# A change to a kernel

A Trainium2 kernel in Tile for eight cores. Each change is traced through the code before it is run; then its result is given, and at the end why.

## The inputs

From the reference program:

~~~python
D_MODEL = 2048
BATCH = 1
SEQ = 512
DEPTH = 1
CHUNK = 64
W_A = D_MODEL // 2
W_B = D_MODEL // 2
D_MIX = W_A + W_B
H_A = 8
D_K = W_A // H_A
D_V = W_A // H_A
CONV_WIDTH = 31
N_IN = 4 * W_A + 3 * W_B
EPS = 1e-6
LB_FLOOR = 1e-30
kernel_name = "hgrn2_conformer_hybrid_trunk"
_drawn_inputs = setup_float32
def setup_float32(seed: int = 0) -> dict:
    key = jax.random.key(0)
    ks = jax.random.split(key, 12)
    f32 = jnp.float32
    x = jax.random.normal(ks[0], (BATCH, SEQ, D_MODEL), f32)
    pre_norm_g = 1.0 + 0.05 * jax.random.normal(ks[1], (DEPTH, D_MODEL), f32)
    post_norm_g = 1.0 + 0.05 * jax.random.normal(ks[2], (DEPTH, D_MODEL), f32)
    w_in = jax.random.normal(ks[3], (DEPTH, D_MODEL, N_IN), f32) * D_MODEL ** -0.5
    lb_logits = 0.5 * jax.random.normal(ks[4], (DEPTH, W_A), f32)
    hg_norm_g = 1.0 + 0.05 * jax.random.normal(ks[5], (DEPTH, D_V), f32)
    dw_kernel = jax.random.normal(ks[6], (DEPTH, CONV_WIDTH, W_B), f32) * CONV_WIDTH ** -0.5
    dw_bias = 0.02 * jax.random.normal(ks[7], (DEPTH, W_B), f32)
    conv_ln_g = 1.0 + 0.05 * jax.random.normal(ks[8], (DEPTH, W_B), f32)
    conv_ln_b = 0.02 * jax.random.normal(ks[9], (DEPTH, W_B), f32)
    w_out = jax.random.normal(ks[10], (DEPTH, D_MIX, D_MODEL), f32) * D_MIX ** -0.5
    return {"x": x, "pre_norm_g": pre_norm_g, "post_norm_g": post_norm_g, "w_in": w_in,
            "lb_logits": lb_logits, "hg_norm_g": hg_norm_g, "dw_kernel": dw_kernel,
            "dw_bias": dw_bias, "conv_ln_g": conv_ln_g, "conv_ln_b": conv_ln_b, "w_out": w_out}
def setup_float32(seed=0):
    import zlib
    import numpy as np
    out = dict(_drawn_inputs(seed))
    spreads = {}
    factors = {'dw_bias': 3.836, 'conv_ln_g': 2.777, 'conv_ln_b': 7.651}
    for name, (base, spread) in spreads.items():
        noise = np.random.default_rng([zlib.crc32(name.encode()), seed]).standard_normal(out[name].shape)
        drawn = base * np.exp(spread * noise) if base else spread * noise
        out[name] = __import__('jax').numpy.asarray(drawn.astype(out[name].dtype))
    for name, factor in factors.items():
        out[name] = (out[name] * factor).astype(out[name].dtype)
    return out
def setup_inputs():
    return {k: jnp.asarray(v).astype(jnp.bfloat16) for k, v in setup_float32(0).items()}
~~~

## The kernel

This version passes the check below.

~~~python
import numpy as np
import ml_dtypes
import concourse.bass as bass
import concourse.tile as tile
from concourse import mybir
from concourse.libnrt import CoreAddress, get_dma_mask_from_physical
from concourse.replica_groups import logical_to_physical_core_id
F32 = mybir.dt.float32
BF = mybir.dt.bfloat16
U16 = mybir.dt.uint16
ALU = mybir.AluOpType
ACT = mybir.ActivationFunctionType
AX = mybir.AxisListType
P = 128
T = 512
D = 2048
KT = D // P
NTT = T // P
DS = D // 8
TAPS = 31
EPS = 1e-6
LB_FLOOR = 1e-30
CL = 192
LEVELS = [1, 2, 4, 8, 16, 32, 64]
GROUPS = [list(range(8))]
G_Q, G_F, G_V, G_GA, G_U, G_UG, G_GB = range(7)
R_LB, R_HG, R_DB, R_LG, R_LBI, R_DW, R_ALL = 0, 1, 2, 3, 4, 5, 36
NTB = 8
AW = T + 4 * (NTB - 1)
def input_shard_spec():
    ax = ("core_a", "core_b", "hbm")
    return {
        "lb_logits": (None, ax),
        "dw_kernel": (None, None, ax),
        "dw_bias": (None, ax),
        "conv_ln_g": (None, ax),
        "conv_ln_b": (None, ax),
        "post_norm_g": (None, ax),
        "w_out": (None, None, ax),
    }
C_MASK, C_ONE2, C_I4, C_ALL = 0, 448, 456, 488
def _const_tables():
    s = np.arange(P)[:, None]
    masks = []
    for m in LEVELS:
        nb = P // (2 * m)
        t = np.concatenate([np.arange(j * 2 * m + m, j * 2 * m + 2 * m) for j in range(nb)])[None, :]
        masks.append(((s // (2 * m)) == (t // (2 * m))) & ((s % (2 * m)) < m))
    masks = np.concatenate(masks, axis=1).astype(np.float32)
    one2 = np.zeros((P, 8), np.float32)
    one2[:, 0] = 1.0
    one2[:, 3] = 1.0
    one2[:, 4] = 1.0 / P
    i4 = np.tile(np.eye(32, dtype=np.float32), (4, 1))
    cb = np.concatenate([masks, one2, i4], axis=1).astype(ml_dtypes.bfloat16)
    return cb
def kernel(tc: tile.TileContext, ins: dict, outs: list) -> None:
    nc = tc.nc
    out = outs[0]
    x = ins["x"][0]
    w_in = ins["w_in"][0]
    w_out = ins["w_out"][0]
    pid = nc.partition_id()
    cb_np = _const_tables()
    cb_d = nc.inline_tensor(cb_np, name="cbtab")
    ET = mybir.EngineType
    from contextlib import ExitStack
    with ExitStack() as es:
        const = es.enter_context(tc.sbuf_pool(name="const", bufs=1))
        big = es.enter_context(tc.sbuf_pool(name="big", bufs=1))
        wk = es.enter_context(tc.sbuf_pool(name="wk", bufs=2))
        pp = es.enter_context(tc.psum_pool(name="pp", bufs=1))
        pt = es.enter_context(tc.psum_pool(name="pt", bufs=3))
        py = es.enter_context(tc.psum_pool(name="py", bufs=4))
        es.enter_context(tc.manual_schedule(
            engines={ET.PE, ET.DVE, ET.Activation, ET.Pool, ET.SP}))
        V, A, G, PE = nc.vector, nc.scalar, nc.gpsimd, nc.tensor
        wg = {g: big.tile([P, KT, P], BF, name=f"w{g}") for g in range(7)}
        wo = big.tile([P, KT, DS], BF, name="wo")
        ident_t = const.tile([P, P], BF, name="ident")
        ident = ident_t[:]
        gvec = const.tile([KT, P], BF, name="gvec")
        vec = const.tile([R_ALL, P], BF, name="vec")
        cb = const.tile([P, C_ALL], BF, name="cb")
        gpost = const.tile([P, DS], BF, name="gpost")
        def load_w(g, k0_=0, k1_=KT):
            nc.sync.dma_start(
                out=wg[g][:, k0_:k1_, :],
                in_=w_in[k0_ * P:k1_ * P, bass.ds(pid * P + g * 1024, P)].rearrange("(k p) n -> p k n", p=P))
        xf = big.tile([P, NTT, D], BF, name="xf")
        def xs(i):
            return xf[:, i, bass.ds(pid * DS, DS)]
        def load_x(h0, h1):
            nc.sync.dma_start(out=xf[:, :, h0 * DS:h1 * DS], in_=x[:, h0 * DS:h1 * DS].rearrange("(i p) n -> p i n", p=P))
        for h in range(3):
            load_x(h, h + 1)
        for c in range(4):
            if c < 3:
                load_w(G_F, 4 * c, 4 * c + 4)
            for h in ((3, 4), (5, 6), (7,), ())[c]:
                load_x(h, h + 1)
        load_w(G_F, 12, 14)
        load_w(G_F, 14, 16)
        load_w(G_UG, 0, 4)
        load_w(G_UG, 4, 8)
        nc.sync.dma_start(out=cb[:], in_=cb_d[:, :])
        load_w(G_UG, 8, 12)
        load_w(G_UG, 12, 16)
        A.dma_start(out=gvec[:], in_=ins["pre_norm_g"].rearrange("a (k p) -> (a k) p", p=P))
        A.preload_act_table_set("sigmoid_and_others")
        def load_rest():
            for k in range(0, KT, 4):
                load_w(G_U, k, k + 4)
            for g in (G_Q, G_V, G_GA, G_GB):
                load_w(g)
            nc.sync.dma_start(out=wo[:], in_=w_out.rearrange("(k p) n -> p k n", p=P))
            nc.sync.dma_start(out=gpost[:], in_=ins["post_norm_g"][:, :].to_broadcast([P, DS]))
        ones = const.tile([P, P], BF, name="ones")
        V.memset(ones[:], 1.0)
        G.affine_select(ident, ones[:], [[1, P]], ALU.is_equal, 0.0, base=0, channel_multiplier=-1)
        G.dma_start(out=vec[R_LB:R_LB + 1, :], in_=ins["lb_logits"][:, :])
        G.dma_start(out=vec[R_DW:R_DW + TAPS, :], in_=ins["dw_kernel"][0])
        G.dma_start(out=vec[R_HG:R_HG + 1, :], in_=ins["hg_norm_g"][:, :])
        G.dma_start(out=vec[R_LBI:R_LBI + 1, :], in_=ins["conv_ln_b"][:, :])
        G.dma_start(out=vec[R_DB:R_DB + 1, :], in_=ins["dw_bias"][:, :])
        G.dma_start(out=vec[R_LG:R_LG + 1, :], in_=ins["conv_ln_g"][:, :])
        negh = const.tile([P, 4], F32, name="negh")
        G.memset(negh[:], -0.5)
        epst = const.tile([P, 1], F32, name="epst")
        G.memset(epst[:], EPS)
        euler = const.tile([P, 1], F32, name="euler")
        G.memset(euler[:], float(np.e))
        wps = pp.tile([P, T], F32, name="wps", tag="pp")
        for r in range(23):
            PE.matmul(wps[:, 0:P], lhsT=ones[:], rhs=ones[:], start=True, stop=True)
        hTk = [big.tile([P, T], BF, name=f"hT{k}") for k in range(KT)]
        ssall = big.tile([P, 8, NTT], F32, name="ssall")
        shall = big.tile([P, 8, 2 * NTT], F32, name="shall")
        mxa = [big.tile([P, 8, n], BF, name=f"mxa{h}") for h, n in enumerate((256, P, P))]
        mxb = [big.tile([P, 8, 256], BF, name=f"mxb{h}") for h in range(2)]
        ssq = [big.tile([P, 8, 1 + i // 3], F32, name=f"ssq{i}") for i in range(NTT)]
        fin = [big.tile([P, 8, DS], BF, name=f"fin{i}") for i in range(NTT)]
        cc = es.enter_context(tc.collective(
            replica_groups=GROUPS, shared_outs=[t[:] for t in [ssall, shall] + mxa + mxb + ssq + fin], sems=21))
        sem_i = [0]
        def gather(dst, src, pattern):
            s_ = cc.sems[sem_i[0]]
            sem_i[0] += 1
            inc = cc.remote_dma_broadcast_einops(dst[:], src, remote_sem=s_, repeat=pattern)
            cc.wait_inc(s_, inc, acquire=[dst[:]])
        gt = const.tile([P, KT], F32, name="gt")
        vt = const.tile([P, R_ALL], F32, name="vt")
        vtb = const.tile([P, TAPS], BF, name="vtb")
        lbt = const.tile([P, 6], F32, name="lbt")
        lg = vt[:, R_LB:R_LB + 1]
        oml = lbt[:, 4:5]
        lbf = lbt[:, 5:6]
        kbs = [big.tile([P, T], BF, name=f"kb{li}") for li in range(7)]
        st = wk.tile([P, NTT], F32, name="st", bufs=1)
        rs = wk.tile([P, NTT], F32, name="rs", bufs=1)
        rv = wk.tile([P, NTT], F32, name="rv", bufs=1)
        def hT(k):
            return hTk[k][:]
        def clear_kb(lo, hi):
            for li in range(lo, hi):
                G.memset(kbs[li][:], 0.0)
        apad = big.tile([P, AW + 4], BF, name="apad")
        G.memset(apad[:, 0:TAPS - 1], 0.0)
        G.memset(apad[:, T + TAPS - 1:], 0.0)
        wsh = const.tile([P, 4, NTB], BF, name="wsh")
        G.memset(wsh[:], 0.0)
        clear_kb(0, 7)
        fps = py.tile([P, T], F32, name="fps", tag="py")
        js = wk.tile([P, NTT, DS], BF, name="js", bufs=1)
        def pair_in(h):
            tps = []
            for k in (2 * h, 2 * h + 1):
                pool, tag = ((pt, "pt"), (pp, "pp"))[k % 4 == 3]
                ps = pool.tile([P, T], BF, name="tp", tag=tag)
                for i in range(NTT):
                    PE.transpose(ps[:, i * P:(i + 1) * P], xf[:, i, k * P:(k + 1) * P], ident)
                tps.append(ps)
            if h == 0:
                gps = py.tile([P, KT], BF, name="gps", tag="py")
                PE.transpose(gps[:], gvec[:], ident_t[0:KT, 0:KT])
                V.tensor_copy(gt[:], gps[:])
            for k, ps in zip((2 * h, 2 * h + 1), tps):
                if k % 2 == (h == 7):
                    V.tensor_scalar(hTk[k][:], ps[:], gt[:, k:k + 1], None, ALU.mult)
                else:
                    A.mul(hTk[k][:], ps[:], gt[:, k:k + 1])
        def pair_f(h):
            for k in (2 * h, 2 * h + 1) if h < 7 else (14, 15):
                PE.matmul(fps[:], lhsT=wg[G_F][:, k, :], rhs=hT(k), start=(k == 0), stop=(k == KT - 1))
        def squares():
            for i in range(NTT):
                if i % 2 == 0:
                    A.activation(js[:, i, :], xs(i), ACT.Square, accum_out=st[:, i:i + 1])
                else:
                    V.scalar_tensor_tensor(js[:, i, :], xs(i), 1.0, xs(i), ALU.mult, ALU.mult,
                                           accum_out=st[:, i:i + 1])
            gather(ssall, st[:], "R p f -> S p R f")
            G.memset(wg[G_U][:, :, 0:1], 0.0)
            load_rest()
        erep = const.tile([P, 4, 4, 32], BF, name="erep")
        def constants1():
            vps = pt.tile([P, R_ALL], BF, name="vps", tag="pt")
            PE.transpose(vps[:], vec[:], ident_t[0:R_ALL, 0:R_ALL])
            V.tensor_copy(vt[:], vps[:])
            V.tensor_copy(vtb[:], vps[:, R_DW:R_ALL])
            V.tensor_tensor(out=lbt[:, 0:1], in0=lg, in1=lg, op=ALU.max)
            V.tensor_tensor(out=lbt[:, 0:1], in0=lg, in1=lbt[:, 0:1], op=ALU.subtract)
            G.tensor_tensor(out=lbt[:, 1:2], in0=euler[:], in1=lbt[:, 0:1], op=ALU.pow)
            V.tensor_copy(erep[:], ident.rearrange("p (g c) -> p g c", g=4).unsqueeze(2).to_broadcast([P, 4, 4, 32]))
        def constants2():
            tps = pt.tile([P, 4, TAPS], F32, name="tps", tag="pt")
            for g in range(4):
                PE.matmul(tps[:, g, :], lhsT=erep[:, g, :, :].rearrange("p j c -> p (j c)"),
                          rhs=vtb[:], start=True, stop=True)
            for j in range(4):
                nb = len(range(j, TAPS, 4))
                V.tensor_copy(wsh[32 * j:32 * j + 32, :, 0:nb], tps[32 * j:32 * j + 32, :, j::4])
            V.reciprocal(lbt[:, 2:3], lbt[:, 1:2])
            V.tensor_tensor(out=lbt[:, 1:2], in0=lbt[:, 1:2], in1=lbt[:, 2:3], op=ALU.mult)
            V.tensor_tensor(out=lbt[:, 3:4], in0=lbt[:, 1:2], in1=lbt[:, 1:2], op=ALU.subtract)
            V.tensor_scalar(oml, lbt[:, 3:4], -1.0, 1.0, ALU.mult, ALU.add)
            V.tensor_scalar(lbf, lbt[:, 3:4], LB_FLOOR, None, ALU.max)
        pair_in(0)
        pair_in(1)
        pair_in(2)
        for h in range(6):
            pair_f(h)
            if h == 1:
                constants1()
            if h % 2:
                for q in ((3, 4), (5, 6), (7,))[h // 2]:
                    pair_in(q)
        squares()
        maskx = big.tile([P, 7, NTT, 64], BF, name="maskx")
        A.copy(maskx[:], cb[:, C_MASK:C_MASK + 448].rearrange("p (l j) -> p l j", l=7)
                      .unsqueeze(2).to_broadcast([P, 7, NTT, 64]))
        pair_f(6)
        pair_f(7)
        def project(g, pool, tag):
            ps = pool.tile([P, T], F32, name="pj", tag=tag)
            for k in range(KT):
                PE.matmul(ps[:], lhsT=wg[g][:, k, :], rhs=hT(k), start=(k == 0), stop=(k == KT - 1))
            return ps
        V.tensor_reduce(rv[:], ssall[:].rearrange("p r f -> p f r"), axis=AX.X, op=ALU.add)
        V.tensor_scalar(rv[:], rv[:], 1.0 / D, EPS, ALU.mult, ALU.add)
        G.tensor_tensor(out=rs[:], in0=rv[:], in1=negh[:], op=ALU.pow)
        dgr = wk.tile([P, NTT, P], BF, name="dgr", bufs=1)
        for i in range(NTT):
            V.tensor_scalar(dgr[:, i, :], ident, rs[:, i:i + 1], None, ALU.mult)
        constants2()
        ugps = py.tile([P, T], F32, name="ugps", tag="py")
        for k in range(14):
            PE.matmul(ugps[:], lhsT=wg[G_UG][:, k, :], rhs=hT(k), start=(k == 0), stop=False)
        rps = pt.tile([P, T], F32, name="rps", tag="pt")
        for i in range(NTT):
            PE.matmul(rps[:, i * P:(i + 1) * P], lhsT=ones[:], rhs=dgr[:, i, :], start=True, stop=True)
        rsb = wk.tile([P, T], F32, name="rsb", bufs=1)
        V.tensor_copy(rsb[:], rps[:])
        zf = wk.tile([P, T], F32, name="zf", bufs=1)
        wd = big.tile([P, 4, NTB, 32], BF, name="wd")
        for g in range(4):
            G.tensor_tensor(
                out=wd[:, g, :, :], in0=cb[:, C_I4:C_I4 + 32].unsqueeze(1).to_broadcast([P, NTB, 32]),
                in1=wsh[:, g, :].unsqueeze(2).to_broadcast([P, NTB, 32]), op=ALU.mult)
        sf = wk.tile([P, T], F32, name="sf", bufs=1)
        snf = wk.tile([P, T], F32, name="snf", bufs=1)
        Km = wk.tile([P, T], F32, name="Km", bufs=1)
        f = wk.tile([P, T], F32, name="f", bufs=1)
        k0 = wk.tile([P, T], BF, name="k0", bufs=1)
        for k in range(14, KT):
            PE.matmul(ugps[:], lhsT=wg[G_UG][:, k, :], rhs=hT(k), start=False, stop=(k == KT - 1))
        sug = wk.tile([P, T], F32, name="sug", bufs=1)
        tots = [f]
        def key_level(li):
            m = LEVELS[li]
            nb = T // (2 * m)
            tv = tots[-1][:].rearrange("p (b two) -> p b two", two=2)
            kv = Km[:].rearrange("p (b two m) -> p b two m", two=2, m=m)
            kbv = kbs[li][:].rearrange("p (b two m) -> p b two m", two=2, m=m)
            G.tensor_copy(kbv[:, :, 0, :], kv[:, :, 0, :])
            ntot = wk.tile([P, nb], F32, name=f"tot{li}", bufs=1)
            V.tensor_tensor(out=ntot[:], in0=tv[:, :, 0], in1=tv[:, :, 1], op=ALU.mult)
            V.tensor_tensor(out=kv[:, :, 0, :], in0=kv[:, :, 0, :],
                            in1=tv[:, :, 1:2].to_broadcast([P, nb, m]), op=ALU.mult)
            tots.append(ntot)
        V.tensor_tensor(out=zf[:], in0=fps[:], in1=rsb[:], op=ALU.mult)
        A.activation(snf[:], zf[:], ACT.Sigmoid, scale=-1.0)
        A.activation(sf[:], zf[:], ACT.Sigmoid)
        V.tensor_tensor(out=sug[:], in0=ugps[:], in1=rsb[:], op=ALU.mult)
        A.activation(sug[:], sug[:], ACT.Sigmoid)
        V.tensor_scalar(Km[:], snf[:], oml, None, ALU.mult)
        V.tensor_scalar(f[:], sf[:], oml, lbf, ALU.mult, ALU.add)
        A.copy(k0[:], Km[:])
        key_level(0)
        V.tensor_tensor(out=sug[:], in0=sug[:], in1=rsb[:], op=ALU.mult)
        key_level(1)
        ps = project(G_U, pp, "pp")
        V.tensor_tensor(out=apad[:, TAPS - 1:T + TAPS - 1], in0=ps[:], in1=sug[:], op=ALU.mult)
        key_level(2)
        acv = big.tile([P, 4, AW], BF, name="acv")
        for j in range(4):
            for g in range(4):
                o_, i_ = acv[32 * j:32 * j + 32, g, :], apad[32 * g:32 * g + 32, j:j + AW]
                if g == 3:
                    A.copy(o_, i_)
                elif g == 2:
                    G.tensor_copy(o_, i_)
                else:
                    V.tensor_copy(o_, i_)
        key_level(3)
        qps = project(G_Q, py, "py")
        cps = py.tile([P, T], F32, name="cps", tag="py")
        for b in range(NTB):
            for g in range(4):
                PE.matmul(cps[32 * g:32 * g + 32, :], lhsT=wd[:, g, b, :], rhs=acv[:, g, 4 * b:4 * b + T],
                          start=(b == 0), stop=(b == NTB - 1))
        scale = float(P) ** -0.5
        q0 = wk.tile([P, T], BF, name="q0", bufs=1)
        Qm = wk.tile([P, T], F32, name="Qm", bufs=1)
        V.scalar_tensor_tensor(q0[:], qps[:], scale, rsb[:], ALU.mult, ALU.mult)
        V.tensor_tensor(out=Qm[:], in0=q0[:], in1=f[:], op=ALU.mult)
        key_level(4)
        yb = big.tile([P, T], BF, name="yb")
        ysq = wk.tile([P, T], BF, name="ysq", bufs=1)
        shl = big.tile([P, 2, NTT], F32, name="shl")
        S = big.tile([P, T], BF, name="S")
        vps4 = pp.tile([P, NTT, P], F32, name="vps4", tag="pp")
        def values(n0, n1):
            for n in range(n0, n1):
                i, k = divmod(n, KT)
                PE.matmul(vps4[:, i, :], lhsT=hT(k)[:, i * P:(i + 1) * P], rhs=wg[G_V][:, k, :],
                          start=(k == 0), stop=(k == KT - 1))
        def merge(li, lps):
            m = LEVELS[li]
            sv = S[:].rearrange("p (b two m) -> p b two m", two=2, m=m)
            mk = maskx[:, li, :, :].rearrange("p c j -> p (c j)").bitcast(U16).rearrange("p (b m) -> p b m", m=m)
            V.copy_predicated(sv[:, :, 1, :], mk,
                              lps[:].rearrange("p c j -> p (c j)").rearrange("p (b m) -> p b m", m=m))
        gbps = py.tile([P, T], F32, name="gbps", tag="py")
        def gate(ps, g, k0_, k1_):
            for k in range(k0_, k1_):
                PE.matmul(ps[:], lhsT=wg[g][:, k, :], rhs=hT(k), start=(k == 0), stop=(k == KT - 1))
        def fill(li):
            values(min(16 * li, 64), min(16 * li + 16, 64))
            gate(gbps, G_GB, *((0, 0), (0, 0), (0, 0), (0, 0), (0, 5), (5, 10), (10, 15))[li])
        kf = wk.tile([P, T], BF, name="kf", bufs=1)
        qf = wk.tile([P, T], BF, name="qf", bufs=1)
        vsb = big.tile([P, NTT, P], BF, name="vsb")
        kn = wk.tile([P, 3, P], BF, name="kn", bufs=1)
        ybt = wk.tile([P, NTT, P], BF, name="ybt", bufs=1)
        st1 = wk.tile([P, 3, P], F32, name="st1", bufs=1)
        stb = wk.tile([P, 3, P], BF, name="stb", bufs=1)
        lv = wk.tile([P, 6, NTT], F32, name="lv", bufs=1)
        ynt = wk.tile([P, NTT, P], BF, name="ynt", bufs=1)
        yn = wk.tile([P, T], BF, name="yn", bufs=1)
        sy = wk.tile([P, T], BF, name="sy", bufs=1)
        prev = None
        for li, m in enumerate(LEVELS):
            nb = T // (2 * m)
            qv = Qm[:].rearrange("p (b two m) -> p b two m", two=2, m=m)
            tv = tots[li][:].rearrange("p (b two) -> p b two", two=2)
            qb = wk.tile([P, T // 2], BF, name=f"qb{li}", bufs=1)
            A.copy(qb[:].rearrange("p (b m) -> p b m", m=m), qv[:, :, 1, :])
            if li == 0:
                A.activation(yb[:], cps[:], ACT.Identity, bias=vt[:, R_DB:R_DB + 1])
            if li == 1:
                A.activation(ysq[:], cps[:], ACT.Square, bias=vt[:, R_DB:R_DB + 1])
            V.tensor_tensor(out=qv[:, :, 1, :], in0=qv[:, :, 1, :],
                            in1=tv[:, :, 0:1].to_broadcast([P, nb, m]), op=ALU.mult)
            if li == 1:
                V.tensor_tensor(out=S[:].rearrange("p (c t) -> p c t", c=NTT), in0=dps[:],
                                in1=ident.unsqueeze(1).to_broadcast([P, NTT, P]), op=ALU.mult)
            if prev is not None:
                merge(li - 1, prev)
            if li < 2:
                key_level(5 + li)
            if li == 2:
                G.tensor_copy(kf[:], Km[:])
            fill(li)
            if li == 0:
                dps = pt.tile([P, NTT, P], F32, name="dps", tag="pt")
                for c in range(NTT):
                    PE.matmul(dps[:, c, :], lhsT=k0[:, c * P:(c + 1) * P], rhs=q0[:, c * P:(c + 1) * P],
                              start=True, stop=True)
            if li == 6:
                A.copy(stb[:], st1[:])
                ynp = pt.tile([P, NTT, P], BF, name="ynp", tag="pt")
                for i in range(NTT):
                    PE.transpose(ynp[:, i, :], ynt[:, i, :], ident)
                gate(gbps, G_GB, 15, 16)
            lps = pt.tile([P, NTT, 64], F32, name="lps", tag="pt")
            for c in range(NTT):
                PE.matmul(lps[:, c, :], lhsT=kbs[li][:, c * P:(c + 1) * P],
                          rhs=qb[:, c * 64:(c + 1) * 64], start=True, stop=True)
            prev = lps
            if li == 1:
                sps = pt.tile([P, 2, NTT], F32, name="sps", tag="pt")
                for u, src in enumerate((yb, ysq)):
                    for i in range(NTT):
                        PE.matmul(sps[:, u, i:i + 1], lhsT=src[:, i * P:(i + 1) * P], rhs=cb[:, C_ONE2:C_ONE2 + 1],
                                  start=True, stop=True)
                A.copy(shl[:], sps[:])
                gather(shall, shl[:].rearrange("p a b -> p (a b)"), "R p f -> S p R f")
            if li == 2:
                ytp = pt.tile([P, NTT, P], BF, name="ytp", tag="pt")
                for i in range(NTT):
                    PE.transpose(ytp[:, i, :], yb[:, i * P:(i + 1) * P], ident)
                A.copy(ybt[:], ytp[:])
            if li == 3:
                kn_ps = pt.tile([P, 3, P], BF, name="kn_ps", tag="pt")
                for c in range(3):
                    PE.transpose(kn_ps[:, c, :], kf[:, c * P:(c + 1) * P], ident)
                A.copy(kn[:], kn_ps[:])
            if li == 3:
                lvs = lv[:, 0:2, :].rearrange("p a b -> p (a b)")
                V.tensor_reduce(lvs, shall[:].rearrange("p r f -> p f r"), axis=AX.X, op=ALU.add)
                V.tensor_scalar(lv[:, 0, :], lv[:, 0, :], -1.0 / 1024, None, ALU.mult)
                V.tensor_scalar(lv[:, 1, :], lv[:, 1, :], 1.0 / 1024, None, ALU.mult)
                V.tensor_tensor(out=lv[:, 2, :], in0=lv[:, 0, :], in1=lv[:, 0, :], op=ALU.mult)
                V.tensor_tensor(out=lv[:, 2, :], in0=lv[:, 1, :], in1=lv[:, 2, :], op=ALU.subtract)
                V.tensor_scalar(lv[:, 2, :], lv[:, 2, :], 0.0, EPS, ALU.max, ALU.add)
                G.tensor_tensor(out=lv[:, 3, :], in0=lv[:, 2, :], in1=negh[:], op=ALU.pow)
                G.tensor_tensor(out=lv[:, 4, :], in0=lv[:, 0, :], in1=lv[:, 3, :], op=ALU.mult)
            if li == 4:
                V.tensor_tensor(out=vsb[:], in0=vps4[:], in1=rs[:].unsqueeze(2).to_broadcast([P, NTT, P]), op=ALU.mult)
            if li == 5:
                ups = pt.tile([P, 3, P], F32, name="ups", tag="pt")
                for c in range(3):
                    PE.matmul(ups[:, c, :], lhsT=kn[:, c, :], rhs=vsb[:, c, :], start=True, stop=True)
                V.tensor_copy(st1[:, 0, :], ups[:, 0, :])
                V.scalar_tensor_tensor(st1[:, 1, :], st1[:, 0, :], tots[-1][:, 1:2], ups[:, 1, :], ALU.mult, ALU.add)
                V.scalar_tensor_tensor(st1[:, 2, :], st1[:, 1, :], tots[-1][:, 2:3], ups[:, 2, :], ALU.mult, ALU.add)
                for i in range(NTT):
                    A.activation(ynt[:, i, :], ybt[:, i, :], ACT.Identity, scale=lv[:, 3, i:i + 1],
                                 bias=lv[:, 4, i:i + 1])
            if li == 6:
                G.tensor_copy(qf[:], Qm[:])
                ynf = ynp[:].rearrange("p c t -> p (c t)")
                A.activation(sy[:], ynf, ACT.Sigmoid, scale=vt[:, R_LG:R_LG + 1], bias=vt[:, R_LBI:R_LBI + 1])
        A.activation(yn[:], ynf, ACT.Identity, scale=vt[:, R_LG:R_LG + 1], bias=vt[:, R_LBI:R_LBI + 1])
        merge(6, prev)
        zgb = wk.tile([P, T], BF, name="zgb", bufs=1)
        sgb = wk.tile([P, T], BF, name="sgb", bufs=1)
        V.tensor_tensor(out=zgb[:], in0=gbps[:], in1=rsb[:], op=ALU.mult)
        gaps = [pp.tile([P, 256], F32, name="gaps0", tag="pp"), pt.tile([P, 256], F32, name="gaps1", tag="pt")]
        def gate_half(h, k0_, k1_):
            for k in range(k0_, k1_):
                PE.matmul(gaps[h][:], lhsT=wg[G_GA][:, k, :], rhs=hT(k)[:, h * 256:(h + 1) * 256],
                          start=(k == 0), stop=(k == KT - 1))
        gate_half(0, 0, 7)
        ops = py.tile([P, T], F32, name="ops", tag="py")
        for c in range(NTT):
            sl = slice(c * P, (c + 1) * P)
            PE.matmul(ops[:, sl], lhsT=vsb[:, c, :], rhs=S[:, sl], start=True, stop=(c == 0))
            if c:
                PE.matmul(ops[:, sl], lhsT=stb[:, c - 1, :], rhs=qf[:, sl], start=False, stop=True)
        osq = wk.tile([P, T], BF, name="osq", bufs=1)
        A.activation(osq[:], ops[:], ACT.Square)
        A.activation(sgb[:], zgb[:], ACT.Sigmoid)
        osb = wk.tile([P, T], BF, name="osb", bufs=1)
        A.mul(osb[:], ops[:], vt[:, R_HG:R_HG + 1])
        V.tensor_tensor(out=yn[:], in0=yn[:], in1=sy[:], op=ALU.mult)
        V.tensor_tensor(out=yn[:], in0=zgb[:], in1=yn[:], op=ALU.mult)
        mixb = [big.tile([P, 256], BF, name=f"mixb{h}") for h in range(2)]
        mixa = [big.tile([P, 256], BF, name=f"mixa{h}") for h in range(2)]
        half = [slice(0, 256), slice(256, 512)]
        gate_half(0, 7, 13)
        oms = pt.tile([P, NTT], F32, name="oms", tag="pt")
        for i in range(NTT):
            PE.matmul(oms[:, i:i + 1], lhsT=osq[:, i * P:(i + 1) * P], rhs=cb[:, C_ONE2 + 4:C_ONE2 + 5],
                      start=True, stop=True)
        orr = wk.tile([P, 2 * NTT], F32, name="orr", bufs=1)
        V.tensor_scalar(orr[:, 0:4], oms[:], EPS, None, ALU.add)
        G.tensor_tensor(out=orr[:, 4:6], in0=orr[:, 0:2], in1=negh[:, 0:2], op=ALU.pow)
        def mix_b(h):
            V.tensor_tensor(out=mixb[h][:], in0=yn[:, half[h]], in1=sgb[:, half[h]], op=ALU.mult)
        mix_b(0)
        gather(mxb[0], mixb[0][:], "R p f -> S p R f")
        G.tensor_tensor(out=orr[:, 6:8], in0=orr[:, 2:4], in1=negh[:, 2:4], op=ALU.pow)
        gate_half(0, 13, 16)
        zga = wk.tile([P, T], BF, name="zga", bufs=1)
        sga = wk.tile([P, T], BF, name="sga", bufs=1)
        odg = wk.tile([P, NTT, P], BF, name="odg", bufs=1)
        rbc = []
        def onorm_rows(h):
            pool, tag = ((pt, "pt"), (pp, "pp"))[h]
            rb = pool.tile([P, 256], F32, name="rbc", tag=tag)
            for u in range(2):
                PE.matmul(rb[:, u * P:(u + 1) * P], lhsT=ones[:], rhs=odg[:, 2 * h + u, :], start=True, stop=True)
            rbc.append(rb)
        def gate_out(h):
            V.tensor_tensor(out=zga[:, half[h]], in0=gaps[h][:], in1=rsb[:, half[h]], op=ALU.mult)
            A.activation(sga[:, half[h]], zga[:, half[h]], ACT.Sigmoid)
        zo = wk.tile([P, T], BF, name="zo", bufs=1)
        def mix_out(h):
            V.tensor_tensor(out=mixa[h][:], in0=zo[:, half[h]], in1=rbc[h][:], op=ALU.mult)
            if h == 0:
                gather(mxa[0], mixa[0][:], "R p f -> S p R f")
            else:
                gather(mxa[1], mixa[1][:, 0:P], "R p f -> S p R f")
        def normed(h):
            V.tensor_tensor(out=zo[:, half[h]], in0=zga[:, half[h]], in1=osb[:, half[h]], op=ALU.mult)
        def gated(h):
            V.tensor_tensor(out=zo[:, half[h]], in0=zo[:, half[h]], in1=sga[:, half[h]], op=ALU.mult)
        gate_out(0)
        for i in (0, 1):
            V.tensor_scalar(odg[:, i, :], ident, orr[:, 4 + i:5 + i], None, ALU.mult)
        normed(0)
        gated(0)
        for i in (2, 3):
            A.mul(odg[:, i, :], ident, orr[:, 4 + i:5 + i])
        gate_half(1, 0, 8)
        onorm_rows(0)
        mix_out(0)
        mix_b(1)
        gather(mxb[1], mixb[1][:], "R p f -> S p R f")
        gate_half(1, 8, 16)
        onorm_rows(1)
        gate_out(1)
        normed(1)
        gated(1)
        mix_out(1)
        A.preload_act_table_set("abs_reciprocal_sqrt_and_small")
        yps = [py.tile([P, DS], F32, name=f"yps{i}", tag="py") for i in range(NTT)]
        y3r = pt.tile([P, DS - CL], F32, name="y3r", tag="pt")
        def y_half(i, src, o, first):
            at, c = src[i // 2], (i % 2) * P
            if src is mxa and i >= 2:
                at, c = mxa[i - 1], 0
            for dst, cols in (((yps[i][:], slice(0, DS)),) if i < 3 else
                              ((yps[3][:, 0:CL], slice(0, CL)), (y3r[:], slice(CL, DS)))):
                for k in range(8):
                    PE.matmul(dst, lhsT=at[:, k, c:c + P],
                              rhs=wo[:, o + k, cols], start=(first and k == 0), stop=(not first and k == 7))
        sq = [wk.tile([P, 1 + i // 3], F32, name=f"sq{i}", bufs=1) for i in range(NTT)]
        jq = wk.tile([P, DS], BF, name="jq")
        rr = wk.tile([P, 4, 3], F32, name="rr", bufs=1)
        yg = [wk.tile([P, DS], F32, name=f"yg{i}", bufs=1) for i in range(NTT)]
        def squares(i):
            if i < 3:
                A.activation(jq[:], yps[i][:], ACT.Square, accum_out=sq[i][:])
            else:
                A.activation(jq[:, 0:CL], yps[3][:, 0:CL], ACT.Square, accum_out=sq[3][:, 0:1])
                A.activation(jq[:, CL:], y3r[:], ACT.Square, accum_out=sq[3][:, 1:2])
            s_ = cc.sems[sem_i[0]]
            sem_i[0] += 1
            inc = cc.remote_dma_broadcast_einops(ssq[i][:], sq[i][:], remote_sem=s_, repeat="R p f -> S p R f",
                                                 local_sem=cc.sems[19])
            cc.wait_inc(s_, inc, acquire=[ssq[i][:]])
        def scaled(i):
            if i < 3:
                V.tensor_tensor(out=yg[i][:], in0=yps[i][:], in1=gpost[:], op=ALU.mult)
            else:
                V.tensor_tensor(out=yg[3][:, 0:CL], in0=yps[3][:, 0:CL], in1=gpost[:, 0:CL], op=ALU.mult)
                V.tensor_tensor(out=yg[3][:, CL:], in0=y3r[:], in1=gpost[:, CL:], op=ALU.mult)
        fsem = cc.sems[11:19]
        SPLIT = (0, 1, 2, 3)
        arrivals = {}
        for i in range(NTT):
            for u in range(2):
                arrivals[i, u] = fsem[len(set(arrivals.values()))] if u == 0 or i in SPLIT else arrivals[i, 0]
        def ship(i, last=False):
            for arm in tc.SwitchCoreId([ET.Pool]):
                rank = arm.logical % 8
                if not rank:
                    continue
                dst = logical_to_physical_core_id(arm.logical - rank, arm.node_id_4)
                to = CoreAddress.from_physical(dst)
                mask = get_dma_mask_from_physical(int(arm) % P, dst)
                cc.remote_dma(fin[i][:, rank, :], fin[i][:, 0, :], remote_sem=arrivals[i, rank // 4], pid=to.pnc,
                              routing_id=to.rid, dma_engine_mask=mask, local_sem=cc.sems[20])
                if last:
                    cc.wait_inc(cc.sems[20], NTT * mask.bit_count(),
                                acquire_for_writing=[t[:, 0, :] for t in fin], block_collective=True)
        def store():
            for arm in tc.SwitchCoreId([ET.Pool, ET.SP]):
                base = arm.logical
                if base % 8:
                    continue
                me = logical_to_physical_core_id(base, arm.node_id_4)
                def arrive(i, r0, r1):
                    inc = sum(get_dma_mask_from_physical(logical_to_physical_core_id(base + r, arm.node_id_4),
                                                         me).bit_count() for r in range(r0, r1))
                    cc.wait_inc(arrivals[i, r0 // 4], inc, acquire=[fin[i][:, r0:r1, :]])
                for i in range(NTT):
                    cuts = ((0, 4), (4, 5), (5, 6), (6, 8)) if i == 0 else ((0, 4), (4, 8))
                    if i not in SPLIT:
                        arrive(i, 1, 8)
                    for r0, r1 in cuts:
                        if i in SPLIT and r0 in (0, 4):
                            arrive(i, max(r0, 1), r0 + 4)
                        nc.sync.dma_start(out=out[0, i * P:(i + 1) * P, r0 * DS:r1 * DS],
                                          in_=fin[i][:, r0:r1, :].rearrange("p r n -> p (r n)"))
        def total(i):
            V.tensor_reduce(rr[:, i, 0:1], ssq[i][:].rearrange("p r f -> p (r f)"), axis=AX.X, op=ALU.add)
            A.activation(rr[:, i, 2:3], rr[:, i, 0:1], ACT.Abs_reciprocal_sqrt, scale=1.0 / D, bias=epst[:])
        def finish(i):
            V.scalar_tensor_tensor(fin[i][:, 0, :], yg[i][:], rr[:, i, 2:3], xs(i), ALU.mult, ALU.add)
        for i in range(2):
            y_half(i, mxb, 8, True)
        y_half(0, mxa, 0, False)
        squares(0)
        gather(mxa[2], mixa[1][:, P:], "R p f -> S p R f")
        scaled(0)
        y_half(1, mxa, 0, False)
        squares(1)
        total(0)
        scaled(1)
        finish(0)
        ship(0)
        total(1)
        finish(1)
        y_half(2, mxb, 8, True)
        y_half(2, mxa, 0, False)
        squares(2)
        ship(1)
        scaled(2)
        total(2)
        finish(2)
        ship(2)
        y_half(3, mxb, 8, True)
        y_half(3, mxa, 0, False)
        squares(3)
        scaled(3)
        total(3)
        finish(3)
        ship(3, last=True)
        store()
        cc.wait_inc(cc.sems[19], 4 * nc.gpsimd.remote_dma_broadcast_local_sem_inc,
                    acquire_for_writing=[t[:] for t in sq], block_collective=True)
~~~

## The check

Each version is built for the chip and then run in the instruction-level simulator with its race detector on. The run must end, and the outputs must be finite and agree with the reference within bounds. A version can fail by a data race, a semaphore race, a deadlock, NaN or inf, wrong values, a read of memory that it has not written, or a refusal by the build. The simulator fills memory that was never written with NaN and refuses most reads of bytes that still belong to an earlier tile. Tile gives a tile its slot at its first write; tiles of one tag take their slots in the order in which the code first writes them, while other ready work may be reordered; a deadlock over slots is found when the kernel is built.

## Change 1, to the kernel above

~~~diff
--- before.py
+++ after.py
@@ -577,6 +577,8 @@
                 if last:
                     cc.wait_inc(cc.sems[20], NTT * mask.bit_count(),
                                 acquire_for_writing=[t[:, 0, :] for t in fin], block_collective=True)
+        def own(i):
+            nc.sync.dma_start(out=out[0, i * P:(i + 1) * P, 0:DS], in_=fin[i][:, 0, :])
         def store():
             for arm in tc.SwitchCoreId([ET.Pool, ET.SP]):
                 base = arm.logical
@@ -588,12 +590,12 @@
                                                          me).bit_count() for r in range(r0, r1))
                     cc.wait_inc(arrivals[i, r0 // 4], inc, acquire=[fin[i][:, r0:r1, :]])
                 for i in range(NTT):
-                    cuts = ((0, 4), (4, 5), (5, 6), (6, 8)) if i == 0 else ((0, 4), (4, 8))
+                    cuts = ((1, 4), (4, 5), (5, 6), (6, 8)) if i == 0 else ((int(i == 1), 4), (4, 8))
                     if i not in SPLIT:
                         arrive(i, 1, 8)
                     for r0, r1 in cuts:
-                        if i in SPLIT and r0 in (0, 4):
-                            arrive(i, max(r0, 1), r0 + 4)
+                        if i in SPLIT and r0 in (0, 1, 4):
+                            arrive(i, max(r0, 1), r0 // 4 * 4 + 4)
                         nc.sync.dma_start(out=out[0, i * P:(i + 1) * P, r0 * DS:r1 * DS],
                                           in_=fin[i][:, r0:r1, :].rearrange("p r n -> p (r n)"))
         def total(i):
@@ -608,13 +610,15 @@
         gather(mxa[2], mixa[1][:, P:], "R p f -> S p R f")
         scaled(0)
         y_half(1, mxa, 0, False)
+        total(0)
         squares(1)
-        total(0)
+        finish(0)
         scaled(1)
-        finish(0)
+        own(0)
         ship(0)
         total(1)
         finish(1)
+        own(1)
         y_half(2, mxb, 8, True)
         y_half(2, mxa, 0, False)
         squares(2)
~~~

### Trace

1. The hunks in order.
 - Hunk 1 adds `own(i)`, an SP DMA from `fin[i][:, 0, :]` ([128, 256] BF) to rows i*128.. and columns 0:256 of `out`, outside any core switch.
 - Hunk 2 makes the first cut in `store()` (1,4) for i = 0 and 1, widens the arrival test to (0, 1, 4), and rewrites the arrival upper bound.
 - Hunk 3 moves `total(0)` before `squares(1)` and `finish(0)` before `scaled(1)`, and adds `own(0)` before `ship(0)` and `own(1)` after `finish(1)`.
 - No pool tag, PSUM bank, shape or semaphore index changes.

2. Is the source of `own` written first? `finish(i)` is a VectorE `scalar_tensor_tensor` into `fin[i][:, 0, :]`. It precedes `own(i)` in the code for i = 0 and i = 1. Tile records the read after write and makes SP wait on VectorE. The source is SBUF, and the row is 256 * 2 = 512 bytes, the same run as the passing cut (4,5). A plain SP DMA copy without a cast is HWDGE work, as the Trainium skill's "DMA: Bandwidth & Descriptors" page allows.

3. Could anything write slot 0 during this read? `ship` sends to `fin[i][:, rank, :]` on the base core, and `if not rank: continue` leaves ranks 1..7. Remote data never lands in slot 0. On a sending core, the remote DMA and `own` both read slot 0, which is harmless. The last wait has `acquire_for_writing=[t[:, 0, :] for t in fin]`. If it counts as a write, it follows `own` in program order and Tile orders it. Nothing writes slot 0 afterwards.

4. Store loop by hand.
 - i=0, (1,4): `arrive(0, max(1,1), 1 // 4 * 4 + 4)` is `arrive(0, 1, 4)`, on `arrivals[0, 0]`. The masks are summed for ranks 1, 2 and 3, the same increment as before.
 - i=0, (4,5): `arrive(0, 4, 8)` on `arrivals[0, 1]`. Cuts (5,6) and (6,8) give no second wait.
 - i=1: `int(i == 1)` is 1, giving (1,4) and (4,8) with `arrive(1,1,4)` and `arrive(1,4,8)`.
 - i=2 and 3: (0,4) gives `arrive(i,1,4)`, and (4,8) gives `arrive(i,4,8)`.
 Each of the eight semaphores is still waited on once, with its old count.

5. Is every output column written on the base core? Rows 0..255 receive columns 0:256 from `own` and 256:2048 from `store`. Rows 256..511 receive 0:2048 from `store`. The column ranges are disjoint, so there is no write after write on `out`.

6. What does `own` do on the seven other cores? It writes that core's own 256 columns into columns 0:256 of its `out`. Were `out` one tensor for all cores, this would race with and corrupt rank 0's data. The printed lines treat `out` as a handle of the core's kernel; other cores previously wrote nothing there, and the result came from the base core alone. With a tensor per core, the extra write lands where no result is taken. The lines that bind `outs` are left out.

7. Does moving `total(0)` create a cycle? It reads `ssq[0]`, filled by `squares(0)` on all cores, which each core issues earlier. `y_half(0)` and `squares(0)` do not need `squares(1)` from any peer. VectorE waits in the reduce, then ScalarE runs the `Abs_reciprocal_sqrt` into `rr[:, 0, 2:3]`, then `squares(1)`. ScalarE waits on VectorE's reduce, whose predecessors are `scaled(0)` and older work. No edge goes back.

8. Does `finish(0)` before `scaled(1)` lack an input? It needs `yg[0]` from `scaled(0)`, `rr[:, 0, 2:3]` from `total(0)` and `xs(0)`, all earlier. `scaled(1)` reads `yps[1]`, whose py slot is not requested again. The PE work already issued does not depend on that VectorE order.

9. Do semaphore assignments shift? `sem_i` advances in `squares(0)`, the `mxa[2]` gather and `squares(1)`, as before, using indices 6, 7 and 8. `total`, `finish` and `own` take none of the collective's semaphores.

10. SP queue: after the loads, only `own(0)`, `own(1)` and `store()` follow. An SP wait for `finish(1)` delays no load and no peer, since `ship` is on Pool.

11. Forecast: the riskiest new access is the unconditional write to `out` on all cores. It is harmless with a tensor per core, as step 6 reads it, and slot 0 is ordered by `finish`. The counts and coverage hold, so a pass is expected, with a shared `out` as the remaining risk.

Verdict before the run: it passes the check (chance of passing: 83 in 100).

### Result

The version passed the check.

## Why change 1 passed

A near version deadlocked:

~~~text
concourse.bass_interp.DeadlockException: Deadlock detected!
 Core 0 deadlocked waiting for Sem97 (barrier_Pool_Activation_PE_DVE_SP_release), sem=0 is_ge 1 in instruction I-15784
 Core 0 deadlocked waiting for Sem112 (collective_11_88), sem=48 is_ge 56 in instruction I-19446
~~~

From that version to this one:

~~~diff
--- before.py
+++ after.py
@@ -596,5 +596,5 @@
                     for r0, r1 in cuts:
                         if i in SPLIT and r0 in (0, 1, 4):
-                            arrive(i, max(r0, 1), r0 + 4)
+                            arrive(i, max(r0, 1), r0 // 4 * 4 + 4)
                         nc.sync.dma_start(out=out[0, i * P:(i + 1) * P, r0 * DS:r1 * DS],
                                           in_=fin[i][:, r0:r1, :].rearrange("p r n -> p (r n)"))
~~~

The likeliest place to break is the arrival count in `store()`. The first cut now starts at 1, so the end of the rank range can no longer be `r0 + 4`. `arrive` sums mask bits over `range(r0, r1)` and declares that total on `arrivals[i, r0 // 4]`. `ship` sends on `arrivals[i, rank // 4]`, so slot 0 receives ranks 1 to 3 only. `r0 // 4 * 4 + 4` gives 4 for `r0` of 0 or 1, and 8 for 4, so declared and sent counts agree.

The near version called `arrive(0, 1, 5)`. It counted rank 4, whose increments go to `arrivals[0, 1]`. Its message shows 48 against 56, which fits ranks 1 to 3 having arrived; the missing 8 is likely rank 4's mask. The mask values are not printed. `collective_11_88` likely is `cc.sems[11]`, the first of `fsem`, so `arrivals[0, 0]`. The first DMA inside `store()` on core 0, which reads ranks 1 to 3, would wait for that count; `own(0)` reads slot 0 and would not.

In the kernel before the change `r0` was only 0 or 4 where `arrive` was called, so `r0 + 4` was right.

The deciding rule, that a declared count must equal what senders add to that slot, follows from the code and from what `cc.wait_inc` does as `arrive` calls it, without `block_collective=True`: it holds no engine itself but announces the total, and this core's later reads of the acquired columns wait until all of it has arrived. `own` is safe because `finish(i)` writes slot 0 first and `store` no longer writes those columns of rows 0 to 255.

On a chip. No chip run of this version is shown, and a pass in the simulator leaves that open.

The trace in hindsight. The forecast was right. Step 4 decided it: it worked out `1 // 4 * 4 + 4` as 4 and found ranks 1, 2 and 3 on `arrivals[0, 0]`, with all eight semaphores keeping their old counts. Step 6 rested on left-out lines, the binding of `outs`; the run shows in the simulator that the extra write on seven cores is neither a reported race nor a wrong value. Step 3 left open whether the last acquire counts as a write; slot 0 has no later writer either way. Step 9's indices 6, 7 and 8 recount correctly.

To carry over. When a loop's start index is moved off a group boundary, recompute every bound derived from it, and check that each declared semaphore total sums exactly the senders that target that slot.
